# A change to a kernel

A Trainium2 kernel in Tile. Each change is traced through the code before it is run; then its result is given, and at the end why.

## The inputs

From the reference program:

~~~python
D_MODEL = 2048
BATCH = 1
SEQ = 256
DEPTH = 1
D_SSM = D_MODEL // 2
D_ATTN = D_MODEL // 2
D_MIX = D_SSM + D_ATTN
SSM_GROUP = 16
N_SSM_GROUPS = D_SSM // SSM_GROUP
SSM_STATE = 64
DT_MIN = 1e-3
DT_MAX = 1e-1
HEAD_DIM = 128
N_HEADS = D_ATTN // HEAD_DIM
N_KV = 2
HPG = N_HEADS // N_KV
CMP_LEN = 32
CMP_STRIDE = 16
CMP_HIDDEN = 256
SLC_LEN = 64
SLC_TOPK = 16
WINDOW = 512
Q_BLOCK = 128
N_BRANCH = 3
N_BUCKETS = 32
MAX_DISTANCE = 1024
PEER_HEADS = 8
PEER_NKEYS = 128
PEER_EXPERTS = PEER_NKEYS * PEER_NKEYS
PEER_DKEY = 256
PEER_TOPK = 16
PEER_CHUNK = 128
KV_COLS = N_BRANCH * 2 * N_KV * HEAD_DIM
GATE_COLS = N_BRANCH * N_HEADS
D_IN = D_SSM + D_ATTN + KV_COLS + GATE_COLS
N_ADA = 6
EPS = 1e-6
NEG = -1e30
FORCED = 1e6
_first_inputs = first_inputs
_narrow_inputs = first_inputs
CHUNK = 64
D_A = 768
K_A = 31
POOL_WINDOWS = (2, 4, 8, 16)
N_POOL_GROUPS = 4
POOL_GROUP = 128
D_B = N_POOL_GROUPS * POOL_GROUP
D_C = 768
K_C = 3
D_IN_2 = 2 * D_A + D_B + 3 * D_C
def setup_inputs(seed=0):
    out = dict(first_inputs(seed))
    for name, value in second_inputs(seed + 1).items():
        if name != "x":
            out[name + "_2"] = value
    return out
def setup_inputs(seed=0):
    import zlib
    import numpy as np
    out = dict(_drawn_inputs(seed))
    spreads = {}
    factors = {}
    for name, (base, spread) in spreads.items():
        noise = np.random.default_rng([zlib.crc32(name.encode()), seed]).standard_normal(out[name].shape)
        drawn = base * np.exp(spread * noise) if base else spread * noise
        out[name] = __import__('jax').numpy.asarray(drawn.astype(out[name].dtype))
    for name, factor in factors.items():
        out[name] = (out[name] * factor).astype(out[name].dtype)
    return out
~~~

## The kernel

This version passes the check below. Parts that the changes do not touch are left out, as marked.

~~~python
from collections import deque
from contextlib import ExitStack
import concourse.bass as bass
from concourse import mybir
F32 = mybir.dt.float32
F32R = mybir.dt.float32r
BF16 = mybir.dt.bfloat16
I32 = mybir.dt.int32
U32 = mybir.dt.uint32
AF = mybir.ActivationFunctionType
OP = mybir.AluOpType
AX = mybir.AxisListType
PSUM = bass.MemoryType.PSUM
DRAM = bass.MemoryType.DRAM
L = 256
D = 2048
KD = 16
EPS = 1e-6
NEG = -1e30
LOG2E = 1.4426950408889634
LN2_HI = 0.693359375
LN2_LO = -2.12194440e-4
MAGIC = 12582912.0
GE = 8
PE_ADA = [4, 5, 6, 7, 0, 1, 2, 3, 8, 9, 10, 11]
DVE_ADA = list(range(48, 96))
NRAW, NW, NADR, NGT = 4, 3, 2, 18
GATE_COST = 3.6
SLOW = ([1] * 9, [0] * 4, [0] * 6 + [1] * 2, [2] * 4, [1] * 16)
PEER_PUMP, MIX_PUMP = (2.6, 3.6, 3.6), (1.8, 1.8, 2.0, 1.8)
VEC = {}
_at = 0
for _name, _n in (
    ("b_ada", 96), ("norm1", 16), ("norm2", 16), ("beta", 16), ("b_glu", 8), ("final", 16),
    ("g_mix", 16), ("b_gate", 48), ("b_glu2", 12), ("w_dw_a", 186), ("b_dw_a", 6), ("ln_g", 6),
    ("ln_b", 6), ("pool_scale", 4), ("w_dw_c", 18), ("g_mlp", 16), ("g_final", 16),
    ("pe_k", 32), ("pe_v", 32), ("ssm_d", 32),
):
    VEC[_name] = (_at, _n)
    _at += _n
NVEC = _at
CON = {}
_at = 0
for _name, _n in (
    ("ident", 128), ("iota", 128), ("valid", 30), ("decay", 64), ("invcnt", 64), ("rows32", 32),
    ("spread", 128), ("shift", 512), ("flip", 128), ("onehot", 384), ("fan", 256),
):
    CON[_name] = (_at, _n)
    _at += _n
NCON, NCON2 = CON["spread"][0], CON["flip"][0]
def program(tc, I, out):
    nc = tc.nc
    V, S, G, T = nc.vector, nc.scalar, nc.gpsimd, nc.tensor
    with ExitStack() as top:
        body(top, tc, nc, V, S, G, T, I, out)
def body(top, tc, nc, V, S, G, T, I, out):
    def pool(name, space=None, stack=top):
        kw = {} if space is None else {"space": space}
        if space != DRAM:
            kw["reuse_waits"] = "tile"
        return stack.enter_context(tc.tile_pool(name=name, bufs=1, **kw))
    cp = pool("cp")
    wp = pool("wp")
    hp = pool("hp")
    start_stack = ExitStack()
    banks = [start_stack.enter_context(tc.tile_pool(name="ps0", bufs=1, space=PSUM, reuse_waits="tile"))]
    dr = pool("dr", DRAM)
    uid = [0]
    def tl(p, shape, dt=F32, tag=None, bufs=1):
        uid[0] += 1
        return p.tile(shape, dt, name=f"{tag}_{uid[0]}", tag=tag, bufs=bufs)
    def mm_bank():
        return tl(banks[0], [128, 512], F32, "mm", 3)
    def aux_bank():
        return tl(banks[0], [128, 512], F32, "aux", 3 if len(banks) > 1 else 2)
    def acc_bank():
        return tl(banks[0], [128, 512], F32, "acc", 2)
    par = tl(cp, [128, 3, 32], F32, "par")
    nc.sync.dma_start(par, I["ssm_par"])
    con = tl(cp, [128, NCON], F32, "con")
    nc.sync.dma_start(con, I["con"][:, :NCON])
    vec = tl(cp, [128, NVEC], F32, "vec")
    nc.sync.dma_start(vec, I["vec"])
    def C(name):
        a, n = CON[name]
        return con[:, a:a + n]
    def VC(name):
        a, n = VEC[name]
        return vec[:, a:a + n]
    ident = C("ident")
    ones = tl(cp, [128, 128], F32, "ones")
    V.memset(ones, 1.0)
    todo = deque()
    fill = deque()
    purse = [0.0]
    slow = deque()
    def pump(us=2.8, nslow=1):
        if fill:
            fill.popleft()()
        purse[0] = min(purse[0] + us, 6.0)
        while todo and purse[0] > 0:
            cost, fn = todo.popleft()
            with tc.issue_after(last_split[0]):
                fn()
            purse[0] -= cost
        for _ in range(nslow):
            if slow:
                slow.popleft()()
    def flush(queue):
        while queue:
            fn = queue.popleft()
            (fn[1] if queue is todo else fn)()
    last_load, last_split = [None], [None]
    def ins_of(i):
        return getattr(i, "ins", i)
    def load_behind(dst, src):
        if last_load[0] is None:
            nc.sync.dma_start(dst, src)
        else:
            with tc.issue_after(ins_of(last_load[0])):
                nc.sync.dma_start(dst, src)
    def load_half(src):
        r = tl(wp, [128, 1024], F32, "raw", NRAW)
        last_load[0] = nc.sync.dma_start(r, src)
        wh = tl(wp, [128, 1024], F32R, "wh", NW)
        wl = tl(wp, [128, 1024], F32R, "wl", NW)
        S.activation(wh, r, AF.Copy)
        last_split[0] = ins_of(V.tensor_tensor(wl, r, wh.bitcast(F32), op=OP.subtract))
        return wh, wl
    def load_w(src):
        return [load_half(src[:, i * 1024:(i + 1) * 1024]) for i in range(2)]
    adp = [None]
    def big_raw():
        return tl(adp[0][0], [128, 2048], F32, "adr", adp[0][1])
    def block(halves, b):
        wh, wl = halves[b // 8]
        o = (b % 8) * 128
        return wh[:, o:o + 128], wl[:, o:o + 128]
    def mm3(p, w, x, st, sp):
        T.matmul(p, w[0], x[0], start=st, stop=False)
        T.matmul(p, w[0], x[1], start=False, stop=False)
        T.matmul(p, w[1], x[0], start=False, stop=sp)
    class Pair:
        def __init__(self, p, n, tag, bufs):
            self.h = [tl(p, [128, 8, L], F32R, tag, bufs) for _ in range((n + 7) // 8)]
            self.l = [tl(p, [128, 8, L], F32R, tag, bufs) for _ in range((n + 7) // 8)]
        def __getitem__(self, k):
            return self.h[k // 8][:, k % 8], self.l[k // 8][:, k % 8]
    def split(dst, src, eng=None):
        S.activation(dst[0], src, AF.Copy)
        V.tensor_tensor(dst[1], src, dst[0].bitcast(F32), op=OP.subtract)
    def gemm_tile(halves, blocks, x, ks=None):
        p = mm_bank()[:, :L]
        ks = list(range(len(blocks))) if ks is None else ks
        for i, (b, k) in enumerate(zip(blocks, ks)):
            mm3(p, block(halves, b), x[k], i == 0, i == len(blocks) - 1)
        return p
    def row_sum(acc):
        p = aux_bank()[:, :L]
        T.matmul(p, ones, acc, start=True, stop=True)
        return p
    def token_sum(acc):
        p = aux_bank()[:, :2]
        for i in range(2):
            T.matmul(p[:, i:i + 1], acc[:, 128 * i:128 * i + 128], ones[:, 0:1], start=True, stop=True)
        return p
    def small():
        return tl(cp, [128, 2], F32, "nsm", 12)
    def rsqrt_tok(m):
        y, t = small(), small()
        S.activation(y, m, AF.Sqrt)
        V.reciprocal(y, y)
        V.tensor_tensor(t, y, y, op=OP.mult)
        V.tensor_tensor(t, t, m, op=OP.mult)
        V.tensor_scalar(t, t, -0.5, 1.5, op0=OP.mult, op1=OP.add)
        V.tensor_tensor(y, y, t, op=OP.mult)
        return y
    def rstd_tok(p, n):
        m = small()
        V.tensor_scalar(m, p, 1.0 / n, EPS, op0=OP.mult, op1=OP.add)
        return rsqrt_tok(m)
    def spread_tok(y, turned=False):
        dg = tl(cp, [128, 2, 128], F32, "diag", 1)
        V.tensor_tensor(dg, ident.unsqueeze(1).to_broadcast([128, 2, 128]), y.unsqueeze(2).to_broadcast([128, 2, 128]),
                        op=OP.mult)
        p = aux_bank()[:, :L]
        T.matmul(p.rearrange("p (c j) -> p j c", j=4) if turned else p, ones, dg.rearrange("p i t -> p (i t)"),
                 start=True, stop=True)
        r = tl(cp, [128, L], F32, "nrm", 3)
        S.activation(r, p, AF.Copy)
        return r
    def rstd_of(acc, n, turned=False):
        return spread_tok(rstd_tok(token_sum(acc), n), turned)
    class SumSq:
        def __init__(self, scp):
            self.acc = tl(scp, [128, L], F32, "ssq", 2)
            self.scp = scp
            self.n = 0
        def add(self, src, scale=1.0, eng=V):
            if self.n == 0:
                S.activation(self.acc, src, AF.Square, scale=scale)
            else:
                t = tl(self.scp, [128, L], F32, "sqt", 2)
                S.activation(t, src, AF.Square, scale=scale)
                eng.tensor_tensor(self.acc, self.acc, t, op=OP.add)
            self.n += 1
    def scaled_pair(dst, src, gain, rstd, shift, scp):
        t = tl(scp, [128, L], F32, "hft", 2)
        V.scalar_tensor_tensor(t, src, gain, rstd, op0=OP.mult, op1=OP.mult)
        S.activation(dst[0], t, AF.Identity, bias=shift)
        V.scalar_tensor_tensor(dst[1], t, shift, dst[0].bitcast(F32), op0=OP.add, op1=OP.subtract)
    def gained(dst, src, gain):
        S.activation(dst[0], src, AF.Copy, scale=gain)
        V.scalar_tensor_tensor(dst[1], src, gain, dst[0].bitcast(F32), op0=OP.mult, op1=OP.subtract)
    b1 = ExitStack()
# ... lines 216 to 218 left out
    norm = cp
    def xtile():
        return tl(cp, [128, 8, L], F32, "b8", 3)
    craw = tl(cp, [128, 16], F32, "craw")
    nc.sync.dma_start(craw, I["c_fm"])
    csig = tl(cp, [128, 16], F32, "csig")
    S.activation(csig, craw, AF.Sigmoid)
# ... lines 226 to 230 left out
    def early_raw():
        n = turn[0] = turn[0] + 1
        if n % 4 == 3:
            return [xtile().rearrange("p a b -> p (a b)")]
        if n % 4 == 0:
            return [tl(kp, [128, 1024], F32, "t4", 2) for _ in range(2)]
        return [big_raw()]
    def ada_parts(b, early=False):
# ... lines 239 to 257 left out
        return [lambda c=c: part(c) for c in range(4)]
    def ada_block(b, early=True):
        for fn in ada_parts(b, early):
            fn()
    def cb_make():
        cb = xtile().rearrange("p a b -> p (a b)")
        nc.sync.dma_start(cb, I["c"].to_broadcast([128, D]))
        sg = big_raw()
        S.activation(sg, cb, AF.Sigmoid)
        V.tensor_tensor(cb, cb, sg, op=OP.mult)
        return cb
    def ada_tile(j):
        raw = big_raw()
        load_behind(raw, I["w_ada_dve"][DVE_ADA.index(j)])
        V.scalar_tensor_tensor(raw, raw, 1.0, cb, op0=OP.mult, op1=OP.mult, accum_out=ada[:, j:j + 1])
    xs = [xtile() for _ in range(2)]
# ... lines 274 to 303 left out
        for i, (wh, wl) in enumerate(halves):
# ... lines 305 to 322 left out
    def smx(n, dt=F32):
        return tl(sp_, [128, n], dt, f"sm{n}", {32: 24, 64: 8, 96: 16}[n])
    def sm():
        return smx(32)
    lr, li, ld = par[:, 0], par[:, 1], par[:, 2]
    def tt(o, a, b, op):
        V.tensor_tensor(o, a, b, op=op)
        return o
    def expo(x, n_=32):
        def sm(dt=F32):
            return smx(n_, dt)
        t = sm()
        V.tensor_scalar(t, x, -87.0, 88.0, op0=OP.max, op1=OP.min)
        n = sm()
        V.tensor_scalar(n, t, LOG2E, MAGIC, op0=OP.mult, op1=OP.add)
# ... lines 338 to 345 left out
        V.tensor_scalar(n, n, 127.0, 8388608.0, op0=OP.add, op1=OP.mult)
        ni = sm(I32)
        V.tensor_copy(ni, n)
        V.scalar_tensor_tensor(q, q, 1.0, ni.bitcast(F32), op0=OP.add, op1=OP.mult)
        return q
    def sincos(x, n_):
        def sm(dt=F32):
            return smx(n_, dt)
        n = sm()
        V.tensor_scalar(n, x, 0.6366197723675814, MAGIC, op0=OP.mult, op1=OP.add)
# ... lines 356 to 363 left out
        V.tensor_single_scalar(q1, q, 1, op=OP.bitwise_and)
        q2 = sm(I32)
        V.tensor_scalar(q2, q, 1, 1, op0=OP.arith_shift_right, op1=OP.bitwise_and)
        qx = sm(I32)
        V.tensor_tensor(qx, q1, q2, op=OP.bitwise_xor)
# ... lines 369 to 374 left out
        V.scalar_tensor_tensor(s, s, 1.0, r, op0=OP.add, op1=OP.mult)
# ... lines 376 to 380 left out
        V.tensor_scalar(c, c, 1.0, None, op0=OP.add)
# ... lines 382 to 395 left out
    def cmul(ore, oim, are, aim, bre, bim, t1, t2, minus=None, eng=V):
        eng.tensor_tensor(t1, are, bre, op=OP.mult)
        eng.tensor_tensor(t2, aim, bim, op=OP.mult)
        eng.tensor_tensor(ore, t1, t2, op=OP.subtract)
        eng.tensor_tensor(t1, are if minus is None else minus, bim, op=OP.mult)
        eng.tensor_tensor(t2, aim, bre, op=OP.mult)
        eng.tensor_tensor(oim, t1, t2, op=OP.add if minus is None else OP.subtract)
    def ssm_params():
# ... lines 404 to 445 left out
        for lev in range(2):
            P_ = ph[:, lev]
# ... lines 448 to 487 left out
        pw = aux_bank().rearrange("p (r x) -> p r x", r=2)
# ... lines 489 to 491 left out
        def a_(r):
            return apow[:, r, :, q0:q0 + 4].rearrange("p k i -> p i k").unsqueeze(3).to_broadcast([128, 4, 5, 16])
        def c_(r):
            return cst[:, r].unsqueeze(2).to_broadcast([128, 4, 5, 16])
# ... lines 496 to 498 left out
        def w_(r):
            return wt[:, 3, r, q0:q0 + 4].unsqueeze(2).to_broadcast([128, 4, 16])
# ... lines 501 to 508 left out
    FULL = list(range(16))
# ... lines 510 to 513 left out
    def t1k():
        return tl(sp_, [128, L], F32, "t1", 9)
    def by_row(d, q):
        return d[q].rearrange("j h i c -> (h i) j c")
    def ssm_store_u(t, p):
        u = t1k().rearrange("p (j c) -> p j c", j=4)
        S.activation(u, p.rearrange("p (c j) -> p j c", j=4), AF.Copy)
        for q in range(2):
            nc.scalar.dma_start(by_row(udr[t], q), u[64 * q:64 * q + 64])
        nc.gpsimd.dma_start(bias[:, t], udr[t].rearrange("q j h i c -> (q j h) (i c)"))
# ... lines 524 to 552 left out
        def ph_(lev, r):
            p = ph[:, lev, r, q0:q0 + 4]
            return (p.unsqueeze(2) if lev == 0 else p.unsqueeze(3)).to_broadcast([128, 4, 8, 8])
        def v8(x):
            return x.rearrange("p (i a b) -> p i a b", i=4, a=8)
# ... lines 558 to 573 left out
        st = sts[t % len(sts)]
        def c63(x):
            return x.rearrange("p (i c) -> p i c", i=4)[:, :, 0:63]
# ... lines 577 to 587 left out
        up, kop, cop, st = mid.pop(t)
        py = aux_bank()[:, :L].rearrange("p (i c) -> p i c", i=4)
# ... lines 590 to 650 left out
    def compress(s):
        got = {}
        def part(c):
# ... lines 654 to 687 left out
            else:
                q = aux_bank()[:, :256].rearrange("p (g d) -> p g d", g=2)
                for g in range(2):
                    for m in range(2):
                        T.matmul(q[:, g], hid[:, m, 128 * g:128 * g + 128], w2[:, 1, m], start=(m == 0), stop=(m == 1))
                S.activation(vc, q, AF.Copy)
        return [lambda c=c: part(c) for c in range(4)]
    fill.extend(compress(0) + compress(1))
    gate = tl(ap_, [128, 2, 32], F32, "gate")
    p = aux_bank()[:, :64].rearrange("p (i g) -> p i g", i=2)
    for i in range(2):
        T.transpose(p[:, i], gsig[:, i * 128:(i + 1) * 128], ident[:32, :32])
    V.tensor_copy(gate, p)
    def relative():
        rb = tl(ap_, [33, 8], F32, "rb")
        V.memset(rb, NEG)
        nc.sync.dma_start(rb[0:32], I["rel_bias"])
        p = aux_bank()[:8, :384]
        T.matmul(p, rb, con2[:33, 128:512], start=True, stop=True)
        rv = tl(ap_, [8, 384], F32, "rv")
        V.tensor_copy(rv, p)
        rdr = tl(dr, [8, 384], F32, "rdr")
        nc.sync.dma_start(rdr, rv)
        for hh in range(8):
            hk = tl(ap_, [128, L], F32, "t1", 8)
            nc.sync.dma_start(hk, bass.AP(tensor=rdr.tensor, offset=rdr.offset + hh * 384, ap=[[1, 128], [1, L]]))
            p = aux_bank()[:, :L]
            T.matmul(p, con2[:, 0:128], hk, start=True, stop=True)
            S.activation(bias[:, hh], p, AF.Copy)
    vsw = tl(ap_, [128, 2, 512], F32, "vsw")
    for f in range(4):
        vt = tl(ap_, [128, L], F32, "t1", 8)
        S.activation(vt, gemm_tile(load_w(win[17 + f]), FULL, h1), AF.Copy)
        p = aux_bank()[:, :L].rearrange("p (i d) -> p i d", i=2)
        for i in range(2):
            T.transpose(p[:, i], vt[:, 128 * i:128 * i + 128], ident)
# ... lines 724 to 730 left out
    def q_tile(f):
        qy[f] = tl(ap_, [128, L], F32, "qy", 11)
        S.activation(qy[f], gemm_tile(load_w(win[9 + f]), FULL, h1), AF.Copy, scale=128.0 ** -0.5)
        pump(0, SLOW[2][f])
    def compressed(g):
        p2 = aux_bank()[:, :256].rearrange("p (i t) -> p i t", i=2)
        for i in range(2):
            nk = 7 if i == 0 else 15
            p = aux_bank()[:, :64].rearrange("p (h n) -> p h n", h=4)
            for hd in range(4):
                T.matmul(p[:, hd, :15], qy[4 * g + hd][:, i * 128:(i + 1) * 128], kc[:, g, 0:15], start=True, stop=True)
            lc = tl(ap_, [128, 4, 16], F32, "lc", 2)
            lv = lc[:, :, :nk]
            V.tensor_tensor(lv, p[:, :, :nk], bias[:, 4 * g:4 * g + 4, 31 + 128 * (1 - i):256:16], op=OP.add)
            mx = tl(ap_, [128, 4], F32, "mx8", 4)
            V.tensor_reduce(mx, lv, axis=AX.X, op=OP.max)
            V.tensor_tensor(lv, lv, mx.unsqueeze(2).to_broadcast([128, 4, nk]), op=OP.subtract)
            S.activation(lv, lv, AF.Exp)
            sm4 = tl(ap_, [128, 4], F32, "mx8", 4)
# ... lines 750 to 753 left out
            G.memset(pc, 0.0)
            V.tensor_tensor(lv, lv, C("valid")[:, 15 * i:15 * i + nk].unsqueeze(1).to_broadcast([128, 4, nk]), op=OP.mult)
            V.tensor_tensor(pc[:, :, :nk], lv, sm4.unsqueeze(2).to_broadcast([128, 4, nk]), op=OP.mult)
            T.transpose(p2[:, i], pc.rearrange("p h n -> p (h n)"), ident)
        S.activation(ptc[:, g].rearrange("p (i t) -> p i t", i=2), p2, AF.Copy)
# ... lines 759 to 761 left out
    def attend_a(hd):
        soft[hd] = []
        for i in range(2):
            n = 128 * (i + 1)
            p = aux_bank()[:, :2 * n].rearrange("p (b s) -> p b s", b=2)
            T.matmul(p, qy[hd][:, i * 128:(i + 1) * 128], ksw[:, hd // 4, :, :n], start=True, stop=True)
            lg = tl(ap_, [128, 2, n], F32, f"lg{i}", 3)
            bsl = bias[:, hd, 128 * (1 - i):256]
            V.tensor_tensor(lg, p, bsl.unsqueeze(1).to_broadcast([128, 2, n]), op=OP.add)
            mx = tl(ap_, [128, 2], F32, "mx2", 8)
            V.tensor_reduce(mx, lg, axis=AX.X, op=OP.max, negate=True)
            sm2 = tl(ap_, [128, 2], F32, "mx2", 8)
            for b in range(2):
# ... lines 775 to 777 left out
            for b in range(2):
                S.activation(lg[:, b], lg[:, b], AF.Copy, scale=sm2[:, b:b + 1])
            soft[hd].append(lg)
    def attend_b(hd):
        g = hd // 4
        pts = []
        for i, lg in enumerate(soft.pop(hd)):
            pt = aux_bank()[:, :256 * (i + 1)].rearrange("p (b s t) -> p b s t", b=2, t=128)
            for b in range(2):
                for s in range(i + 1):
                    T.transpose(pt[:, b, s], lg[:, b, s * 128:(s + 1) * 128], ident)
            pts_ = tl(ap_, [128, 2, i + 1, 128], F32, f"pts{i}", 2)
            S.activation(pts_, pt, AF.Copy)
            pts.append(pts_)
        po = acc_bank()[:, :L]
        r = 32 * (hd % 4)
        T.matmul(po, vc[r:r + 32, g], ptc[r:r + 32, g], start=True, stop=False)
        for i in range(2):
            for b in range(2):
                for s in range(i + 1):
                    T.matmul(po[:, i * 128:(i + 1) * 128], vsw[:, s, b * 256 + g * 128:b * 256 + g * 128 + 128],
                             pts[i][:, b, s], start=False, stop=(i == 1 and b == 1 and s == 1))
        ss_a.add(po)
        mixed[8 + hd] = tl(ap_, [128, L], F32R, "qy", 11), ql[hd // 4][:, hd % 4]
        gained(mixed[8 + hd], po, VC("beta")[:, 8 + hd:9 + hd])
    q_tile(0)
    q_tile(1)
# ... lines 805 to 814 left out
    compressed(1)
    zp = Pair(hp, 8, "hp", 4)
    for t in range(8):
        split(zp[t], z8[:, t])
    ss_s = SumSq(norm)
    zm = Pair(hp, 8, "hp", 4)
    for c in range(4):
        hv = load_w(I["w_glu"][c])
        for f in range(2):
# ... lines 824 to 830 left out
            mixed[t] = zm[t]
            gained([v.rearrange("p (c j) -> p j c", j=4) for v in zm[t]], o.rearrange("p (j c) -> p j c", j=4),
                   VC("beta")[:, t:t + 1])
        if c == 0:
# ... lines 835 to 843 left out
    V.tensor_tensor(g1, ada[:, 32:48], VC("b_ada")[:, 32:48], op=OP.add)
    xs = [xtile() for _ in range(2)]
    for i in range(2):
        nc.sync.dma_start(xs[i], I["x"][:, i * 8:(i + 1) * 8, :])
    ss2 = SumSq(norm)
    def out_tile(d):
        hv = load_w(I["w_out"][d])
        p = mm_bank().rearrange("p (s t) -> p s t", s=2)
        for s in (1, 0):
            for k in range(8 * s, 8 * s + 8):
                mm3(p[:, s], block(hv, k), mixed[k], k == 8 * s, k == 8 * s + 7)
        return p
    ahead = deque([out_tile(0)])
    rs = [None, rstd_of(ss_a.acc, 1024)]
    for d in range(16):
        if d < 15:
            ahead.append(out_tile(d + 1))
        if d == 0:
            rs[0] = rstd_of(ss_s.acc, 1024, True)
        p = ahead.popleft()
        xt = xs[d // 8][:, d % 8]
        t1, t2 = tl(ap_, [128, L], F32, "t1", 8), tl(ap_, [128, L], F32, "t1", 8)
        V.tensor_tensor(t1, p[:, 1], rs[1], op=OP.mult)
        V.tensor_tensor(t2, p[:, 0], rs[0], op=OP.mult)
        G.tensor_tensor(t1, t1, t2, op=OP.add)
        V.scalar_tensor_tensor(xt, t1, g1[:, d:d + 1], xt, op0=OP.mult, op1=OP.add)
        ss2.add(xt, eng=G if d < 15 else V)
        pump(0, SLOW[4][d])
    flush(slow)
    gain2 = tl(cp, [128, 16], F32, "gain2")
    V.tensor_tensor(gain2, ada[:, 64:80], VC("b_ada")[:, 64:80], op=OP.add)
    V.scalar_tensor_tensor(gain2, gain2, 1.0, VC("norm2"), op0=OP.add, op1=OP.mult)
    sh2 = tl(cp, [128, 16], F32, "sh2")
    V.tensor_tensor(sh2, ada[:, 48:64], VC("b_ada")[:, 48:64], op=OP.add)
    rstd2 = rstd_of(ss2.acc, D)
    b1.close()
    pp = ExitStack()
    pe = pool("pe", stack=pp)
    xdr = tl(dr, [128, 16, L], F32, "xdr")
    for i in range(2):
        nc.sync.dma_start(xdr[:, 8 * i:8 * i + 8], xs[i])
    h2 = Pair(hp, 16, "hp", 4)
    for k in range(KD):
        scaled_pair(h2[k], xs[k // 8][:, k % 8], gain2[:, k:k + 1], rstd2, sh2[:, k:k + 1], norm)
    acts = {}
    eslot = tl(pe, [128, 3, L], F32, "eslot")
    se_stack = ExitStack()
    se_ = pool("sel", stack=se_stack)
    keys = tl(se_, [128, 2, 128], F32, "keys")
    nc.sync.dma_start(keys, I["peer_keys"])
    iota = C("iota")
    iota16 = tl(se_, [128, 16], BF16, "iota16")
    V.tensor_copy(iota16, iota[:, 0:16])
    v12 = [tl(se_, [128, 8, 2, 16], F32, "v12", 2) for _ in range(2)]
    i12 = [tl(se_, [128, 8, 2, 16], U32, "i12", 2) for _ in range(2)]
    sv = [tl(se_, [128, 8, 16], F32, "sv", 2) for _ in range(2)]
    si = [tl(se_, [128, 8, 16], U32, "si", 2) for _ in range(2)]
    def top16(vals, idx, src, n):
        V.max(vals[:, 0:8], src)
        V.max_index(idx[:, 0:8], vals[:, 0:8], src)
        rest = tl(se_, [128, 128], F32, "rest", 2)[:, :n]
        V.match_replace(rest, vals[:, 0:8], src, -3.0e38)
        V.max(vals[:, 8:16], rest)
        V.max_index(idx[:, 8:16], vals[:, 8:16], rest)
    def select(hd, q1, q2):
        for i in range(2):
            p = aux_bank()[:, :256]
            T.matmul(p[:, 0:128], q1[:, i * 128:(i + 1) * 128], keys[:, 0], start=True, stop=True)
            T.matmul(p[:, 128:256], q2[:, i * 128:(i + 1) * 128], keys[:, 1], start=True, stop=True)
            sc = tl(se_, [128, 2, 128], F32, "sc", 2)
            S.activation(sc.rearrange("p a b -> p (a b)"), p, AF.Copy)
            for a in range(2):
                yield
                top16(v12[i][:, hd, a], i12[i][:, hd, a], sc[:, a], 128)
            yield
            cand = tl(se_, [128, 88], F32, "cand", 2)
            for r0, nr, w, at in ((0, 1, 16, 0), (1, 3, 8, 16), (4, 12, 4, 40)):
                V.tensor_tensor(cand[:, at:at + nr * w].rearrange("p (r c) -> p r c", r=nr),
                                v12[i][:, hd, 0, r0:r0 + nr].unsqueeze(2).to_broadcast([128, nr, w]),
                                v12[i][:, hd, 1, 0:w].unsqueeze(1).to_broadcast([128, nr, w]), op=OP.add)
            top16(sv[i][:, hd], si[i][:, hd], cand, 88)
            yield
    esel = [tl(se_, [128, 3, 128], F32, "esel", 2) for _ in range(2)]
    def slots(i, h0, nh):
        n = 16 * nh
        heads = slice(h0, h0 + nh)
        es = esel[i][:, :, 16 * h0:16 * h0 + n]
        pos = si[i][:, heads].rearrange("p h s -> p (h s)")
        sh = tl(se_, [128, 3, n], U32, "sh", 1)
        V.tensor_single_scalar(sh[:, 0], pos, 3, op=OP.logical_shift_right)
        V.tensor_single_scalar(sh[:, 1], pos, 2, op=OP.logical_shift_right)
# ... lines 935 to 939 left out
        V.scalar_tensor_tensor(r, f[:, 0], -1.0, r, op0=OP.add, op1=OP.max)
        V.tensor_scalar(u, r, 4.0, 24.0, op0=OP.mult, op1=OP.add)
        V.tensor_scalar(w, r, 8.0, 8.0, op0=OP.mult, op1=OP.add)
        V.tensor_tensor(u, u, w, op=OP.min)
        V.scalar_tensor_tensor(u, r, 16.0, u, op0=OP.mult, op1=OP.min)
        yield
        rc = tl(se_, [128, 2, n], BF16, "rc", 1)
        V.tensor_copy(rc[:, 0], r)
        V.tensor_tensor(rc[:, 1], f[:, 2], u, op=OP.subtract)
        num = tl(se_, [128, nh, 2, 16], BF16, "num", 1)
        V.tensor_copy(num, i12[i][:, heads])
        for a in range(2):
            yield
            hot = tl(se_, [128, n, 16], BF16, "hot", 1)
            V.tensor_tensor(hot, rc[:, a].unsqueeze(2).to_broadcast([128, n, 16]),
                            iota16.unsqueeze(1).to_broadcast([128, n, 16]), op=OP.is_equal)
            h4 = hot.rearrange("p (h s) r -> p h s r", h=nh)
            V.tensor_tensor(h4, h4, num[:, :, a].unsqueeze(2).to_broadcast([128, nh, 16, 16]), op=OP.mult)
            yield
            for m in (8, 4, 2):
                V.tensor_tensor(hot[:, :, 0:m], hot[:, :, 0:m], hot[:, :, m:2 * m], op=OP.add)
            V.tensor_tensor(es[:, a], hot[:, :, 0], hot[:, :, 1], op=OP.add)
        yield
        e = sv[i][:, heads]
        top = tl(se_, [128, nh], F32, "first", 1)
        V.tensor_copy(top, e[:, :, 0])
        V.tensor_tensor(e, e, top.unsqueeze(2).to_broadcast([128, nh, 16]), op=OP.subtract)
        S.activation(e, e, AF.Exp)
        se = tl(se_, [128, nh], F32, "se", 1)
        V.tensor_reduce(se, e, axis=AX.X, op=OP.add)
        V.reciprocal(se, se)
        V.tensor_tensor(es[:, 2].rearrange("p (h s) -> p h s", h=nh), e, se.unsqueeze(2).to_broadcast([128, nh, 16]), op=OP.mult)
        yield
        if h0 + nh < 8:
            return
        p = aux_bank()[:, :384].rearrange("p (a t) -> p a t", a=3)
        for a in range(3):
            T.transpose(p[:, a], esel[i][:, a], ident)
        S.activation(eslot[:, :, i * 128:(i + 1) * 128], p, AF.Copy)
    def in_pieces(run, n, cost):
        for _ in range(n):
            todo.append((cost, lambda: next(run, None)))
    NG = 128 // GE
    gdr = tl(dr, [16, 128, 128, 16], F32, "gdr")
    gst = {}
    AHEAD = 6
    def up_tile(g, e):
        if e == 0:
            acts[g] = tl(pe, [128, GE, L], F32, "act", AHEAD)
        p = gemm_tile(load_w(I["peer_u"][g * GE + e]), FULL, h2)
        S.activation(acts[g][:, e], p, AF.Gelu_apprx_tanh)
    def gate_tokens(b):
        if b % 2 == 0:
            gst[0] = tl(ga, [128, 128, 16], F32, "gst", 2)
        st = gst[0]
        io = iota.unsqueeze(1).to_broadcast([128, 4, 128])
        for q in range(2):
            t = 8 * b + 4 * q
            def fan(col):
                return col[:, t:t + 4].unsqueeze(2).to_broadcast([128, 4, 128])
            oh2 = tl(ga, [128, 4, 128], F32R, "oh2", 2)
            oh1 = tl(ga, [128, 4, 128], F32, "oh1", 2)
            row = tl(ga, [128, 4, 2, 128], F32R, "row", 2)
            V.tensor_tensor(oh1, io, fan(eslot[:, 0]), op=OP.is_equal)
            V.tensor_tensor(oh2, io, fan(eslot[:, 1]), op=OP.is_equal)
            for j in range(4):
                S.activation(row[:, j, 0], oh1[:, j], AF.Copy, scale=gh[:, t + j:t + j + 1].bitcast(F32))
            G.tensor_tensor(row[:, :, 1], oh1, fan(gl), op=OP.mult)
            for i in range(2):
                p = aux_bank().rearrange("p (t a e) -> p t a e", t=2, a=2)
                for j in range(2):
                    T.matmul(p[:, j].rearrange("p a e -> p (a e)"), oh2[:, 2 * i + j],
                             row[:, 2 * i + j].rearrange("p a e -> p (a e)"), start=True, stop=True)
                at = (t + 2 * i) % 16
                o = st[:, :, at:at + 2].rearrange("p e t -> p t e")
                S.activation(o, p[:, :, 0], AF.Copy)
                V.tensor_tensor(o, p[:, :, 1], o, op=OP.add)
        if b % 2:
            nc.sync.dma_start(gdr[b // 2], st)
    def weigh(g):
        gt = tl(pw, [128, 16, GE, 16], F32, "p8", 4)
        nc.sync.dma_start(gt, gdr[:, :, g * GE:(g + 1) * GE, :].rearrange("b p e t -> p b e t"))
        a = acts.pop(g)
        w = Pair(pw, GE, "p8", 4)
        for q in range(4):
            sl = slice(q * GE // 4, (q + 1) * GE // 4)
            V.tensor_tensor(a[:, sl].rearrange("p e (b t) -> p e b t", t=16), a[:, sl].rearrange("p e (b t) -> p e b t", t=16),
                            gt[:, :, sl].rearrange("p b e t -> p e b t"), op=OP.mult)
            S.activation(w.h[0][:, sl], a[:, sl], AF.Copy)
            V.tensor_tensor(w.l[0][:, sl], a[:, sl], w.h[0][:, sl].bitcast(F32), op=OP.subtract)
        return w
    def down(src, w, d_done):
        for dp in range(8):
            hv = load_w(src[dp])
            for f in range(2):
                p = gemm_tile(hv, list(range(8 * f, 8 * f + 8)), w)
                d_done(2 * dp + f, p)
    ups = deque((g, e) for g in range(NG) for e in range(GE))
    for hd in range(8):
        qs = []
        for a in range(2):
            q = tl(se_, [128, L], F32, "pq", 4)
            S.activation(q, gemm_tile(load_w(I["peer_w_q"][2 * hd + a]), FULL, h2), AF.Copy)
            qs.append(q)
            pump(PEER_PUMP[0])
        in_pieces(select(hd, *qs), 8, 0.9)
        if hd >= 2:
            up_tile(*ups.popleft())
            pump(PEER_PUMP[0])
        if hd % 4 == 3:
            for i in range(2):
                in_pieces(slots(i, hd - 3, 4), 8, 0.9)
    while todo:
        up_tile(*ups.popleft())
        pump(PEER_PUMP[1])
    se_stack.close()
    ga_stack = ExitStack()
    ga = pool("gates", stack=ga_stack)
    gh, gl = tl(ga, [128, L], F32R, "gh"), tl(ga, [128, L], F32, "gl")
    S.activation(gh, eslot[:, 2], AF.Copy)
    V.tensor_tensor(gl, eslot[:, 2], gh.bitcast(F32), op=OP.subtract)
    for b in range(32):
        todo.append((GATE_COST, lambda b=b: gate_tokens(b)))
    while todo:
        up_tile(*ups.popleft())
        pump(PEER_PUMP[2])
    ga_stack.close()
    pw = pool("pw", stack=pp)
    while len(ups) > (NG - AHEAD) * GE:
        up_tile(*ups.popleft())
    ss3, ss4 = SumSq(norm), SumSq(norm)
    gmix = tl(cp, [128, 16], F32, "gmix")
    V.tensor_tensor(gmix, VC("final"), VC("g_mix"), op=OP.mult)
    last = {}
    def moe_done(d, p):
        xt = xs[d // 8][:, d % 8]
        if g == 0:
            S.activation(xt, p, AF.Copy)
            return
        if g < NG - 1:
            V.tensor_tensor(xt, p, xt, op=OP.add)
            if g == NG - 2:
                V.scalar_tensor_tensor(xt, xt, g2[:, d:d + 1], last["x"][d // 8][:, d % 8], op0=OP.mult, op1=OP.add)
            return
        V.scalar_tensor_tensor(xt, p, g2[:, d:d + 1], xt, op0=OP.mult, op1=OP.add)
        eng = G if d < 14 else V
        ss3.add(xt, eng=eng)
        ss4.add(xt, scale=VC("final")[:, d:d + 1], eng=eng)
        gained(last["h"][d], xt, gmix[:, d:d + 1])
    adp[0] = pw, 1
    g2 = tl(cp, [128, 16], F32, "g2")
    for g in range(NG):
        w = weigh(g)
        if 1 <= g <= 8:
            for j in range(2):
                ada_tile(78 + 2 * g + j)
        if g == NG - 2:
            V.tensor_tensor(g2, ada[:, 80:96], VC("b_ada")[:, 80:96], op=OP.add)
            last["x"] = [tl(pe, [128, 8, L], F32, "act", AHEAD) for _ in range(2)]
            for i in range(2):
                nc.sync.dma_start(last["x"][i], xdr[:, 8 * i:8 * i + 8])
        if g == NG - 1:
            h = last["h"] = Pair(hp, 16, "hp", 4)
        down(I["peer_v"][g], w, moe_done)
        for e in range(GE):
            if ups:
                up_tile(*ups.popleft())
    p3 = token_sum(ss3.acc)
    m4 = small()
    V.tensor_scalar(m4, p3, EPS / D, EPS * EPS, op0=OP.mult, op1=OP.add)
    V.scalar_tensor_tensor(m4, token_sum(ss4.acc), 1.0 / D, m4, op0=OP.mult, op1=OP.add)
    rab = spread_tok(rsqrt_tok(m4))
    ra = spread_tok(rstd_tok(p3, D))
    pp.close()
    p2_ = ExitStack()
    b2 = pool("b2", stack=p2_)
    abc = Pair(b2, 16, "B8", 4)
    early_stack = ExitStack()
    b2e = pool("b2e", stack=early_stack)
    def u1():
        return tl(b2e, [128, L], F32, "u1", 8)
    def later(cost, fn, *a, **kw):
        todo.append((cost, lambda: fn(*a, **kw)))
    r2 = tl(b2e, [128, L], F32, "r2")
    V.tensor_tensor(r2, rab, rab, op=OP.mult)
    def rescale(k):
        xt = xs[k // 8][:, k % 8]
        V.scalar_tensor_tensor(xt, xt, VC("final")[:, k:k + 1], ra, op0=OP.mult, op1=OP.mult)
    w_in2 = I["w_in2"]
    ua = tl(b2e, [128, 6, 30 + L], F32, "ua")
    V.memset(ua[:, :, 0:30], 0.0)
    va = tl(b2e, [128, 6, L], F32, "va")
    mu = tl(b2e, [128, L], F32, "mu")
    wa = VC("w_dw_a").rearrange("p (i k) -> p i k", i=6)
    def conv_a(i):
        def first():
            V.tensor_scalar(va[:, i], ua[:, i, 0:L], wa[:, i, 0:1], VC("b_dw_a")[:, i:i + 1], op0=OP.mult, op1=OP.add)
        def tap(k):
            V.scalar_tensor_tensor(va[:, i], ua[:, i, k:k + L], wa[:, i, k:k + 1], va[:, i], op0=OP.mult, op1=OP.add)
        def total():
            if i == 0:
                V.tensor_copy(mu, va[:, 0])
            else:
                V.tensor_tensor(mu, mu, va[:, i], op=OP.add)
        later(0.4, first)
        for k in range(1, 31):
            later(0.35, tap, k)
        later(0.35, total)
    for i in range(6):
        pa = gemm_tile(load_w(w_in2[2 * i]), FULL, h)
        ta = u1()
        V.tensor_tensor(ta, pa, rab, op=OP.mult)
        pump(MIX_PUMP[0])
        pg = gemm_tile(load_w(w_in2[2 * i + 1]), FULL, h)
        sg = u1()
        V.tensor_tensor(sg, pg, rab, op=OP.mult)
        S.activation(sg, sg, AF.Sigmoid, bias=VC("b_glu2")[:, 6 + i:7 + i])
        V.scalar_tensor_tensor(ua[:, i, 30:], ta, VC("b_glu2")[:, i:i + 1], sg, op0=OP.add, op1=OP.mult)
        pump(MIX_PUMP[0])
        conv_a(i)
    for k in range(KD):
# ... lines 1161 to 1163 left out
    for i in range(6):
        gc = u1()
        S.activation(gc, gemm_tile(load_w(w_in2[12 + 2 * i]), FULL, h), AF.Copy)
        pump(MIX_PUMP[1])
        px = gemm_tile(load_w(w_in2[13 + 2 * i]), FULL, h)
        cin = tl(b2e, [128, 2 + L], F32, "cin", 2)
        V.memset(cin[:, 0:2], 0.0)
        V.tensor_tensor(gc, px, gc, op=OP.mult)
# ... lines 1172 to 1176 left out
        V.tensor_tensor(co, co, rab, op=OP.mult)
        convs.append(co)
        pump(MIX_PUMP[1] - 0.8)
    for i in range(6):
        t = u1()
        V.tensor_tensor(t, gemm_tile(load_w(w_in2[24 + i]), FULL, h), convs[i], op=OP.mult)
        split(abc[10 + i], t)
        pump(MIX_PUMP[0])
    wg = tl(b2e, [128, 4, 128], F32, "wg")
    nc.sync.dma_start(wg, I["w_pool"])
    def pooled(g, zb):
        w = 2 << g
# ... lines 1189 to 1198 left out
        V.tensor_tensor(po[:, 0:16], po[:, 0:16], zb[:, 0:16], op=OP.subtract)
        p = aux_bank()[:, :L]
        T.matmul(p, wg[:, g], po, start=True, stop=True)
        t = u1()
        S.activation(t, p, AF.Copy, scale=VC("pool_scale")[:, g:g + 1])
        split(abc[6 + g], t)
    for g in range(4):
        zb = u1()
        V.tensor_tensor(zb, gemm_tile(load_w(w_in2[30 + g]), FULL, h), rab, op=OP.mult)
        pump(MIX_PUMP[3])
        todo.appendleft((2.5, lambda g=g, zb=zb: pooled(g, zb)))
    ln = {}
    def ln_mean():
        ln["mean"] = tl(b2e, [128, L], F32, "mu2")
        S.activation(ln["mean"], row_sum(mu), AF.Copy, scale=1.0 / 768)
        ln["ss"] = SumSq(norm)
    def ln_center(i):
        V.tensor_tensor(va[:, i], va[:, i], ln["mean"], op=OP.subtract)
        ln["ss"].add(va[:, i])
    def ln_rstd():
        ln["r"] = rstd_of(ln["ss"].acc, 768)
    def ln_silu(i):
        t = u1()
        V.scalar_tensor_tensor(t, va[:, i], VC("ln_g")[:, i:i + 1], ln["r"], op0=OP.mult, op1=OP.mult)
        sg = u1()
        S.activation(sg, t, AF.Sigmoid, bias=VC("ln_b")[:, i:i + 1])
        V.scalar_tensor_tensor(t, t, VC("ln_b")[:, i:i + 1], sg, op0=OP.add, op1=OP.mult)
        split(abc[i], t)
# ... lines 1227 to 1234 left out
    def gate_row(d):
        gates[d] = []
        for b in range(3):
            gt = tl(b2, [128, L], F32, "gt", NGT)
            V.tensor_tensor(gt, gemm_tile(load_w(I["w_gate"][3 * d + b]), FULL, h), rab, op=OP.mult)
            S.activation(gt, gt, AF.Sigmoid, bias=VC("b_gate")[:, 16 * b + d:16 * b + d + 1])
            gates[d].append(gt)
            if todo:
                pump(MIX_PUMP[2])
    def merge(d):
        if not branch:
            early_stack.close()
            branch["merged"] = Pair(pool("b2l", stack=p2_), 16, "mg", 4)
        hv = load_w(I["w_abc"][d])
        gts = gates.pop(d)
        for b, (lo, hi) in enumerate(((0, 6), (6, 10), (10, 16))):
            bl = list(range(lo, hi))
            p = gemm_tile(hv, bl, abc, ks=bl)
            V.tensor_tensor(gts[b], p, gts[b], op=OP.mult)
        V.tensor_tensor(gts[0], gts[0], gts[1], op=OP.add)
        V.tensor_tensor(gts[0], gts[0], gts[2], op=OP.add)
        split(branch["merged"][d], gts[0])
    at = 0
    for d in range(16):
        gate_row(d)
        if len(gates) * 3 + 3 > NGT:
            flush(todo)
        for _ in range(2):
            if not todo and at <= d:
                merge(at)
                at += 1
    while at < 16:
        merge(at)
        at += 1
    merged = branch["merged"]
    ss5 = SumSq(norm)
    hm = Pair(hp, 16, "hp", 4)
    for d in range(16):
        p = gemm_tile(load_w(I["w_o"][d]), FULL, merged)
        xt = xs[d // 8][:, d % 8]
        V.tensor_tensor(xt, p, xt, op=OP.add)
        ss5.add(xt)
        gained(hm[d], xt, VC("g_mlp")[:, d:d + 1])
    r5 = rstd_of(ss5.acc, D)
    p2_.close()
# ... lines 1280 to 1283 left out
    def mlp_up(g):
        hid[g] = Pair(ml, 8, "hid", 6)
        for e in range(8):
            p = gemm_tile(load_w(I["w_up"][8 * g + e]), FULL, hm)
            t = tl(ml, [128, L], F32, "m1", 4)
            V.tensor_tensor(t, p, r5, op=OP.mult)
            V.scalar_tensor_tensor(t, t, 0.0, t, op0=OP.max, op1=OP.mult)
            split(hid[g][e], t)
    mlp_up(0)
    for g in range(8):
        if g + 1 < 8:
            mlp_up(g + 1)
        def mlp_done(d, p, last=(g == 7)):
            xt = xs[d // 8][:, d % 8]
            V.tensor_tensor(xt, p, xt, op=OP.add)
            if last:
                ss6.add(xt)
                S.activation(xt, xt, AF.Copy, scale=VC("g_final")[:, d:d + 1])
        down(I["w_down"][g], hid.pop(g), mlp_done)
    r6 = rstd_of(ss6.acc, D)
    for d in range(16):
        xt = xs[d // 8][:, d % 8]
# ... lines 1306 to 1309 left out
def _fm(w, blocks=None):
    import numpy as np
    k, f = w.shape
    return np.ascontiguousarray(w.reshape(k // 128, 128, f // 128, 128).transpose(2, 1, 0, 3)).reshape(f // 128, 128, k)
def _cols(v):
    return v.reshape(-1, 128).T
def _spread(w, axis):
    import numpy as np
    w = np.moveaxis(w, axis, 0)
    v = w.reshape((-1, 4, 2, 16) + w.shape[1:])
    v = np.moveaxis(v, 1, 3).reshape(w.shape)
    return np.moveaxis(v, 0, axis)
def layout(a):
# ... lines 1323 to 1345 left out
    r["w_out"] = _fm(np.concatenate([_spread(w[:1024], 0), w[1024:]]))
    def st(v):
        return v.reshape(32, 2, 64).transpose(1, 2, 0).reshape(128, 32)
    ldt = np.broadcast_to(a["ssm_log_dt"][0][:, None], (64, 64))
# ... lines 1350 to 1421 left out
def kernel(**inputs):
# ... lines 1423 to 1428 left out
    I = {k[3:]: nc.dram_tensor(k, v.shape, mybir.dt.from_np(v.dtype), kind="ExternalInput").ap() for k, v in arrays.items()}
    out = nc.dram_tensor("out_0", (16, 128, L), F32, kind="ExternalOutput").ap()
# ... lines 1431 to 1436 left out
~~~

## The check

Each version is built for the chip and then run in the instruction-level simulator with its race detector on. The run must end, and the outputs must be finite and agree with the reference within bounds. A version can fail by a data race, a semaphore race, a deadlock, NaN or inf, wrong values, a read of memory that it has not written, or a refusal by the build. The simulator fills memory that was never written with NaN and refuses most reads of bytes that still belong to an earlier tile. Tile gives a tile its slot at its first write; tiles of one tag take their slots in the order in which the code first writes them, while other ready work may be reordered; a deadlock over slots is found when the kernel is built.

## Change 1, to the kernel above

~~~diff
--- before.py
+++ after.py
@@ -22,12 +22,13 @@
 LN2_LO = -2.12194440e-4
 MAGIC = 12582912.0
 GE = 8
+AHEAD = 8
 PE_ADA = [4, 5, 6, 7, 0, 1, 2, 3, 8, 9, 10, 11]
 DVE_ADA = list(range(48, 96))
 NRAW, NW, NADR, NGT = 4, 3, 2, 18
-GATE_COST = 3.6
+GATE_COST, LEAD = 1.8, 2
 SLOW = ([1] * 9, [0] * 4, [0] * 6 + [1] * 2, [2] * 4, [1] * 16)
-PEER_PUMP, MIX_PUMP = (2.6, 3.6, 3.6), (1.8, 1.8, 2.0, 1.8)
+PEER_PUMP, MIX_PUMP = (2.6, 3.4, 2.8), (1.8, 1.8, 2.0, 1.8)
 VEC = {}
 _at = 0
 for _name, _n in (
@@ -886,6 +887,8 @@
     for k in range(KD):
         scaled_pair(h2[k], xs[k // 8][:, k % 8], gain2[:, k:k + 1], rstd2, sh2[:, k:k + 1], norm)
     acts = {}
+    free = [tl(pe, [128, GE, L], F32, f"act{i}") for i in range(AHEAD - 3)]
+    free[2:2] = [xtile(), *xs]
     eslot = tl(pe, [128, 3, L], F32, "eslot")
     se_stack = ExitStack()
     se_ = pool("sel", stack=se_stack)
@@ -982,51 +985,60 @@
     NG = 128 // GE
     gdr = tl(dr, [16, 128, 128, 16], F32, "gdr")
     gst = {}
-    AHEAD = 6
     def up_tile(g, e):
         if e == 0:
-            acts[g] = tl(pe, [128, GE, L], F32, "act", AHEAD)
+            acts[g] = free.pop(0)
         p = gemm_tile(load_w(I["peer_u"][g * GE + e]), FULL, h2)
         S.activation(acts[g][:, e], p, AF.Gelu_apprx_tanh)
-    def gate_tokens(b):
-        if b % 2 == 0:
+    rows = deque()
+    def gate_rows(q):
+        t = 4 * q
+        io = iota.unsqueeze(1).to_broadcast([128, 4, 128])
+        def fan(col):
+            return col[:, t:t + 4].unsqueeze(2).to_broadcast([128, 4, 128])
+        oh2 = tl(ga, [128, 4, 128], F32R, "oh2", LEAD + 1)
+        oh1 = tl(ga, [128, 4, 128], F32, "oh1", 2)
+        row = tl(ga, [128, 4, 2, 128], F32R, "row", LEAD + 1)
+        V.tensor_tensor(oh1, io, fan(eslot[:, 0]), op=OP.is_equal)
+        V.tensor_tensor(oh2, io, fan(eslot[:, 1]), op=OP.is_equal)
+        for j in range(4):
+            S.activation(row[:, j, 0], oh1[:, j], AF.Copy, scale=gh[:, t + j:t + j + 1].bitcast(F32))
+        G.tensor_tensor(row[:, :, 1], oh1, fan(gl), op=OP.mult)
+        rows.append((oh2, row))
+    def gate_tokens(q):
+        if q % 4 == 0:
             gst[0] = tl(ga, [128, 128, 16], F32, "gst", 2)
-        st = gst[0]
-        io = iota.unsqueeze(1).to_broadcast([128, 4, 128])
-        for q in range(2):
-            t = 8 * b + 4 * q
-            def fan(col):
-                return col[:, t:t + 4].unsqueeze(2).to_broadcast([128, 4, 128])
-            oh2 = tl(ga, [128, 4, 128], F32R, "oh2", 2)
-            oh1 = tl(ga, [128, 4, 128], F32, "oh1", 2)
-            row = tl(ga, [128, 4, 2, 128], F32R, "row", 2)
-            V.tensor_tensor(oh1, io, fan(eslot[:, 0]), op=OP.is_equal)
-            V.tensor_tensor(oh2, io, fan(eslot[:, 1]), op=OP.is_equal)
-            for j in range(4):
-                S.activation(row[:, j, 0], oh1[:, j], AF.Copy, scale=gh[:, t + j:t + j + 1].bitcast(F32))
-            G.tensor_tensor(row[:, :, 1], oh1, fan(gl), op=OP.mult)
-            for i in range(2):
-                p = aux_bank().rearrange("p (t a e) -> p t a e", t=2, a=2)
-                for j in range(2):
-                    T.matmul(p[:, j].rearrange("p a e -> p (a e)"), oh2[:, 2 * i + j],
-                             row[:, 2 * i + j].rearrange("p a e -> p (a e)"), start=True, stop=True)
-                at = (t + 2 * i) % 16
-                o = st[:, :, at:at + 2].rearrange("p e t -> p t e")
-                S.activation(o, p[:, :, 0], AF.Copy)
-                V.tensor_tensor(o, p[:, :, 1], o, op=OP.add)
-        if b % 2:
-            nc.sync.dma_start(gdr[b // 2], st)
-    def weigh(g):
-        gt = tl(pw, [128, 16, GE, 16], F32, "p8", 4)
+        oh2, row = rows.popleft()
+        for i in range(2):
+            p = aux_bank().rearrange("p (t a e) -> p t a e", t=2, a=2)
+            for j in range(2):
+                T.matmul(p[:, j].rearrange("p a e -> p (a e)"), oh2[:, 2 * i + j],
+                         row[:, 2 * i + j].rearrange("p a e -> p (a e)"), start=True, stop=True)
+            at = 4 * (q % 4) + 2 * i
+            o = gst[0][:, :, at:at + 2].rearrange("p e t -> p t e")
+            S.activation(o, p[:, :, 0], AF.Copy)
+            V.tensor_tensor(o, p[:, :, 1], o, op=OP.add)
+        if q % 4 == 3:
+            nc.sync.dma_start(gdr[q // 4], gst[0])
+    def gate_step(q):
+        if q >= LEAD:
+            gate_tokens(q - LEAD)
+        if q < 64:
+            gate_rows(q)
+    def gates_of(g):
+        gt = tl(pw, [128, 16, GE, 16], F32, "p8", 5)
         nc.sync.dma_start(gt, gdr[:, :, g * GE:(g + 1) * GE, :].rearrange("b p e t -> p b e t"))
+        return gt
+    def weigh(g, gt):
         a = acts.pop(g)
-        w = Pair(pw, GE, "p8", 4)
+        w = Pair(pw, GE, "p8", 5)
         for q in range(4):
             sl = slice(q * GE // 4, (q + 1) * GE // 4)
             V.tensor_tensor(a[:, sl].rearrange("p e (b t) -> p e b t", t=16), a[:, sl].rearrange("p e (b t) -> p e b t", t=16),
                             gt[:, :, sl].rearrange("p b e t -> p e b t"), op=OP.mult)
             S.activation(w.h[0][:, sl], a[:, sl], AF.Copy)
             V.tensor_tensor(w.l[0][:, sl], a[:, sl], w.h[0][:, sl].bitcast(F32), op=OP.subtract)
+        free.append(a)
         return w
     def down(src, w, d_done):
         for dp in range(8):
@@ -1058,51 +1070,58 @@
     gh, gl = tl(ga, [128, L], F32R, "gh"), tl(ga, [128, L], F32, "gl")
     S.activation(gh, eslot[:, 2], AF.Copy)
     V.tensor_tensor(gl, eslot[:, 2], gh.bitcast(F32), op=OP.subtract)
-    for b in range(32):
-        todo.append((GATE_COST, lambda b=b: gate_tokens(b)))
+    for q in range(64 + LEAD):
+        todo.append((GATE_COST, lambda q=q: gate_step(q)))
+    n0 = len(ups)
     while todo:
         up_tile(*ups.popleft())
         pump(PEER_PUMP[2])
+    print("ups", 128 - n0, n0 - len(ups))
     ga_stack.close()
     pw = pool("pw", stack=pp)
-    while len(ups) > (NG - AHEAD) * GE:
-        up_tile(*ups.popleft())
     ss3, ss4 = SumSq(norm), SumSq(norm)
     gmix = tl(cp, [128, 16], F32, "gmix")
     V.tensor_tensor(gmix, VC("final"), VC("g_mix"), op=OP.mult)
-    last = {}
     def moe_done(d, p):
-        xt = xs[d // 8][:, d % 8]
+        xt, sm = xs[d // 8][:, d % 8], total[d // 8][:, d % 8]
         if g == 0:
-            S.activation(xt, p, AF.Copy)
+            S.activation(sm, p, AF.Copy)
             return
         if g < NG - 1:
-            V.tensor_tensor(xt, p, xt, op=OP.add)
+            V.tensor_tensor(sm, p, sm, op=OP.add)
             if g == NG - 2:
-                V.scalar_tensor_tensor(xt, xt, g2[:, d:d + 1], last["x"][d // 8][:, d % 8], op0=OP.mult, op1=OP.add)
+                V.scalar_tensor_tensor(xt, sm, g2[:, d:d + 1], xt, op0=OP.mult, op1=OP.add)
             return
         V.scalar_tensor_tensor(xt, p, g2[:, d:d + 1], xt, op0=OP.mult, op1=OP.add)
         eng = G if d < 14 else V
         ss3.add(xt, eng=eng)
         ss4.add(xt, scale=VC("final")[:, d:d + 1], eng=eng)
-        gained(last["h"][d], xt, gmix[:, d:d + 1])
+        gained(last[d], xt, gmix[:, d:d + 1])
     adp[0] = pw, 1
     g2 = tl(cp, [128, 16], F32, "g2")
+    gt = gates_of(0)
+    for _ in range(2):
+        up_tile(*ups.popleft())
+    w = weigh(0, gt)
+    wn = weigh(1, gates_of(1))
+    while len(ups) > (NG - AHEAD) * GE:
+        up_tile(*ups.popleft())
+    total = [free.pop(0) for _ in range(2)]
     for g in range(NG):
-        w = weigh(g)
+        if g:
+            w = wn if g == 1 else weigh(g, gates_of(g))
         if 1 <= g <= 8:
             for j in range(2):
                 ada_tile(78 + 2 * g + j)
         if g == NG - 2:
             V.tensor_tensor(g2, ada[:, 80:96], VC("b_ada")[:, 80:96], op=OP.add)
-            last["x"] = [tl(pe, [128, 8, L], F32, "act", AHEAD) for _ in range(2)]
             for i in range(2):
-                nc.sync.dma_start(last["x"][i], xdr[:, 8 * i:8 * i + 8])
+                nc.sync.dma_start(xs[i], xdr[:, 8 * i:8 * i + 8])
         if g == NG - 1:
-            h = last["h"] = Pair(hp, 16, "hp", 4)
+            h = last = Pair(hp, 16, "hp", 4)
         down(I["peer_v"][g], w, moe_done)
         for e in range(GE):
-            if ups:
+            if g > 1 and ups:
                 up_tile(*ups.popleft())
     p3 = token_sum(ss3.acc)
     m4 = small()
~~~

### Trace

1. Diff by hunk.
- Constants: `AHEAD = 8` global, `GATE_COST, LEAD = 1.8, 2`, new `PEER_PUMP`.
- After `h2`: five `act{i}` tiles in `pe`, then `free[2:2] = [xtile(), *xs]`, which adds one tile of tag `b8` (3 slots, pool `cp`) and lends out `xs`.
- `up_tile`: takes its group buffer from `free`.
- Gates: `gate_rows` and `gate_tokens` are split, with a deque `rows`; `oh2` and `row` get 3 slots; `gst` and `gdr` are indexed by q.
- `gates_of`/`weigh`: tag `p8` goes from 4 to 5 slots; `free.append(a)`.
- Main: 66 gate steps, a print, sums in `total`, the first two weighs hoisted, `xs` reloaded from `xdr` at g = 14, and the ups loop runs only for g > 1.

2. Gate pipeline. Does each token step find its rows? q=0 and q=1 only build rows. q=2 runs `gate_tokens(0)`, which pops row 0, and then `gate_rows(2)`. q=65 runs `gate_tokens(63)` and builds none. At most two pairs are queued when a pop comes, against three slots. `gate_rows` at q=63 has t = 252..255, inside 256 columns. `gst` is new at token steps 0, 4, ..., 60. Columns `4*(q%4)+2*i` run 0, 2, ..., 14 and fill all 16. The DMA to `gdr[q // 4]` covers 0..15 and is issued after its fourth step. Closed by `if q % 4 == 3`.

3. Engines. GpSimd reads `oh1` and `gl` and writes `row`, all in SBUF, so the Trainium skill's ban on GpSimd touching PSUM is kept. Each matmul output `p[:, j]` is 256 fp32 columns, two to a bank. Each has `start=True` on disjoint columns with nothing accumulated afterwards. The skill's PSUM page says `first_mm` clears bits and not data, so the first half survives.

4. Counts of ups. Select work costs 8·8·0.9 + 4·8·0.9 = 86.4. Its 22 pumps of 2.6 give about 57, leaving about 29, or roughly nine ups at 3.4. With the six from the `hd` loop that is about 15. Gates cost 66·1.8 = 118.8, about 42 ups at 2.8. The total is about 57, plus two makes 59. `weigh(0)` and `weigh(1)` need 16 and have them. The `while` then runs to 64, that is groups 0..7. Initial `free` has 8 entries, so `pop` never meets an empty list there.

5. `p8` slots. `gates_of(0)` takes 1 and `Pair(pw, GE)` takes 2. `gt` is done after the weigh. The second set is 1 + 2. The held peak is w(0) 2 + gt(1) 1 + w(1) 2 = 5, equal to `"p8", 5`. At g=2, `gates_of(2)` takes one slot, and its pair takes the second once w(0) has gone. Nothing later than `weigh` is needed to free w(0), so this closes. In space, `pe` loses one 8 KiB buffer and `pw` gains one. In the gates phase, `oh2` grows by 2 KiB and `row` by 4 KiB against the 8 KiB given back.

6. Tag `b8`. How many tiles are alive when the new `xtile()` is first written? `xtile` is `tl(cp, [128, 8, L], F32, "b8", 3)`. Two slots are held by the second `xs`, used to the end of the kernel. `cb_make` begins with `cb = xtile()...` and returns that tile. `ada_tile` reads it: `V.scalar_tensor_tensor(raw, raw, 1.0, cb, ...)`. The expert loop still has `if 1 <= g <= 8: ... ada_tile(78 + 2 * g + j)`, columns 80..95. No line after `b1.close()` makes `cb` anew (only five lines inside `slots` are hidden there). The assignment of the outer `cb` lies in left-out lines, but the only maker shown returns a `b8` tile. So `cb` holds the third slot until `ada_tile(95)` at g=8. The new tile is a fourth.

7. Could the scheduler free a slot by reordering? The new tile is `free[2]`, group 2's buffer. Its first write is the Gelu of `up_tile(2, 0)`, the 17th up, early in the gates phase. It needs a slot:
- From `xs`: those tiles are used by groups 3 and 4 and by `moe_done`, all later.
- From `cb`: this needs all 16 `ada_tile`s, whose `raw` comes from `adp[0] = pw, 1`.

Pool `pw` opens after `ga_stack.close()`, and `load_behind` puts each of these loads behind earlier weight loads, those of the first `down` among them, whose matmuls need `w(0)` and so the finished `gdr`. The gate steps are issued under `tc.issue_after(last_split[0])`, behind the weight splits of successive up tiles. Those splits need `wh`/`wl` slots (3). These are freed by matmuls that need `mm` banks (3), and the banks are freed by the blocked Gelu. The chain is: Gelu → `b8` slot → last read of `cb` → weight loads of `down` → `w(0)` → end of gates → splits → matmuls → `mm` bank → Gelu. It is a cycle. Even without the gates, `down` for g ≤ 8 and `weigh(2)` stand behind group 2.

8. Does the old code have this load? It allocated `act` from `pe` only, so `b8` held `cb` and two `xs`, exactly 3. The fourth live tile comes from the diff.

9. Rotation of `free`, with X the new tile. Initial order: a0, a1, X, xs0, xs1, a2, a3, a4. `total` becomes a0, a1. Then `weigh(g)` frees and group g+6 takes:
- g=2: X to group 8
- g=3: xs0 to group 9
- g=4: xs1 to group 10
- g=5, 6, 7: a2, a3, a4 to groups 11, 12, 13
- g=8: `acts[8]` = X to group 14
- g=9: `acts[9]` = xs0 to group 15

At g=14, `nc.sync.dma_start(xs[i], xdr[...])` overwrites xs0, and `moe_done` writes into it. At g=15 `weigh` reads xs0 as group 15's activations and multiplies it in place. Both the last group and half of the residual would be wrong. The values stay finite and Tile orders the accesses, so this would be wrong values, met only in a run.

10. `xs` as activations in groups 3 and 4: the copies to `xdr` and the reads for `h2` come earlier in program order, and Tile orders write after read on the same tile. No race is left here.

11. Weighing. Two faults stand: a fourth live tile of a three-slot tag, found at the build, and the overwrite of group 15's buffer, which would appear in the output. The first is met first. Its one soft point is the hidden assignment of `cb`; if `cb` were a copy elsewhere, wrong values would follow instead. The forecast is a deadlock over `b8` slots.

Verdict before the run: it deadlocks (chance of passing: 3 in 100).

### Result

The version deadlocked.

~~~text
DeadlockException: Deadlock detected!
Tile b8_1175_6344 (needed by I-9063, InstActivation from kernel.py::992) is waiting for a slot of tag 'b8' of pool 'cp' (bufs=3); all of that tag's slots are held by b8_342_1670, b8_950_5035, b8_951_5036.
Tile mm_1634_9303 (needed by I-9304, InstMatmult from kernel.py::141) is waiting for a slot of tag 'mm' of pool 'ps' (bufs=3); all of that tag's slots are held by mm_1586_9014, mm_1599_9097, mm_1616_9199.
Tile wh_1644_9381 (needed by I-9383, InstActivation from kernel.py::128) is waiting for a slot of tag 'wh' of pool 'wp' (bufs=3); all of that tag's slots are held by wh_1629_9293, wh_1632_9299, wh_1641_9375.
Tile aux_1653_9460 (needed by I-9461, InstMatmult from kernel.py::1015) is waiting for a slot of tag 'aux' of pool 'ps' (bufs=3); all of that tag's slots are held by aux_1647_9435, aux_1648_9440, aux_1652_9455.
Tile raw_1673_9565 (needed by I-9566, InstDMACopy from kernel.py::125) is waiting for a slot of tag 'raw' of pool 'wp' (bufs=4); all of that tag's slots are held by raw_1643_9379, raw_1657_9476, raw_1660_9482, raw_1670_9559.
If the tiles on a line above must be live at the same time, raise bufs= for their tag or give some of them another tag.
  line 1450, in kernel: with tile.TileContext(nc) as tc:
~~~

## Trying a fix

Steps 6 and 7 found this: `b8_1175` is the new `xtile()`, refused a fourth slot while `b8_342` (likely `cb`) and `b8_950`, `b8_951` (`xs`) hold three. The last `cb` readers must precede its first write. Step 9's rotation also needs mending.

~~~diff
--- before.py
+++ after.py
@@ -889,5 +889,5 @@
     acts = {}
     free = [tl(pe, [128, GE, L], F32, f"act{i}") for i in range(AHEAD - 3)]
-    free[2:2] = [xtile(), *xs]
+    free[4:4] = [xtile(), *xs]
     eslot = tl(pe, [128, 3, L], F32, "eslot")
     se_stack = ExitStack()
@@ -1048,4 +1048,5 @@
                 d_done(2 * dp + f, p)
     ups = deque((g, e) for g in range(NG) for e in range(GE))
+    adp[0] = se_, 1
     for hd in range(8):
         qs = []
@@ -1056,4 +1057,6 @@
             pump(PEER_PUMP[0])
         in_pieces(select(hd, *qs), 8, 0.9)
+        for j in range(2):
+            ada_tile(80 + 2 * hd + j)
         if hd >= 2:
             up_tile(*ups.popleft())
@@ -1098,5 +1101,4 @@
         ss4.add(xt, scale=VC("final")[:, d:d + 1], eng=eng)
         gained(last[d], xt, gmix[:, d:d + 1])
-    adp[0] = pw, 1
     g2 = tl(cp, [128, 16], F32, "g2")
     gt = gates_of(0)
@@ -1111,7 +1113,4 @@
         if g:
             w = wn if g == 1 else weigh(g, gates_of(g))
-        if 1 <= g <= 8:
-            for j in range(2):
-                ada_tile(78 + 2 * g + j)
         if g == NG - 2:
             V.tensor_tensor(g2, ada[:, 80:96], VC("b_ada")[:, 80:96], op=OP.add)
~~~

All sixteen `ada_tile` calls now finish in the selection phase, so `cb` can release its slot before group 4 first writes the new tile. With `free[4:4]`, `xs` serves groups 5, 6, 11 and 12, all weighed before the reload at g = 14; groups 14 and 15 use `pe` tiles. The 8 KiB `adr` tile moves from `pw` into `sel`, which looks small enough. Hidden space totals and a later slot deadlock remain risks. Chance of passing: 82 in 100.

The patched version passed the check.

The run confirms that with the last sixteen `ada_tile` calls in the selection phase three `b8` slots suffice and the hidden space total fits; it was not made on a chip. That `cb` is the first holder rested on left-out lines. The patch cures the fault and keeps eight buffers, but gives up interleaving those calls with `down`. No run tested `free[4:4]` alone. A list without the borrowed tile is another place to mend.

## Why change 1 failed

The rule comes from the code and the message: tag `b8` of pool `cp` has three slots, and a fourth tile must wait until the last use of one of the three. Before the change the expert groups took their buffers from `pe`, so nothing asked `b8` for a fourth slot while `cb` and both `xs` tiles were still to be read.

A buffer lent to a rotating list must also be out of use before other code overwrites it; step 9 has that case.

On a chip. The build stops while the instructions are being ordered, so no program exists and nothing reaches a chip.

The trace in hindsight. The forecast was right. Steps 6 and 7 decided it, by the count of live tiles and by the cycle. Step 6 has one false aside, "only five lines inside `slots` are hidden there": more gaps follow `b1.close()`, such as the one after `for k in range(KD):`, but all come after the last `ada_tile`. Step 5 miscounts one point: at g=2 the pair takes two slots, not one, and both come from w(0), so five still suffice. Its identification of `cb` rested on a left-out assignment; the passing run, which changed only the place of the readers of `cb`, the pool of their `adr` tile and the order of `free`, supports it. Step 9's second fault recounts correctly but was never run by itself. The patched version lacks it: `xs[0]` serves groups 5 and 11 and `xs[1]` serves 6 and 12, all weighed before g = 14.

To carry over. When a change takes one more tile from an existing tag, list every tile of that tag still used later, helper tiles such as `cb` included, and compare with its slot count. When long-lived tiles are lent to a rotating list, follow the rotation to the last group.
